# A change to a kernel

A Trainium2 kernel in Tile. Each change is traced through the code before it is run; then its result is given, and at the end why.

## The inputs

From the reference program:

~~~python
D_MODEL = 1024
BATCH = 1
SEQ = 128
DEPTH = 2
DEC_BATCH = 1
DEC_SEQ = 1024
PAST_LEN = 256
GRID_W = 64
GROUP_W = D_MODEL // 4
HEAD_DIM = 64
MLA_HEADS = GROUP_W // HEAD_DIM
MLA_NOPE = 64
MLA_ROPE = 32
MLA_VDIM = HEAD_DIM
MLA_KV_RANK = 128
MLA_QK = MLA_NOPE + MLA_ROPE
SWA_HEADS = GROUP_W // HEAD_DIM
SWA_KV_HEADS = 2
SWA_HD = HEAD_DIM
SWA_WINDOW = 128
SWA_BLOCK = 128
GDN_HEADS = GROUP_W // HEAD_DIM
GDN_DK = HEAD_DIM
GDN_DV = HEAD_DIM
GDN_CONV = 3
GDN_CHUNK = 64
HY_WIDTH = GROUP_W
HY_ORDER = 2
HY_CONV = 3
HY_BANDS = 8
HY_EMB = 1 + 2 * HY_BANDS
HY_FF = 64
D_FF = 4 * D_MODEL
Q_BLOCK = 128
ROPE_BASE = 10000.0
EPS = 1e-6
F32 = jnp.float32
IN_SIZES = (MLA_HEADS * MLA_QK, MLA_KV_RANK, MLA_ROPE,
            SWA_HEADS * SWA_HD, SWA_KV_HEADS * SWA_HD, SWA_KV_HEADS * SWA_HD,
            GDN_HEADS * (2 * GDN_DK + GDN_DV), GDN_HEADS * GDN_DV, 2 * GDN_HEADS, 2 * GDN_HEADS,
            (HY_ORDER + 1) * HY_WIDTH)
IN_COLS = sum(IN_SIZES)
~~~

## The kernel

This version passes the check below. Parts that the changes do not touch are left out, as marked.

~~~python
import contextlib
import itertools
import math
import numpy as np
import concourse.bass as bass
import concourse.bacc as bacc
import concourse.tile as tile
from concourse import mybir
from concourse.bass_utils import run_bass_kernel_spmd
F32 = mybir.dt.float32
F32R = mybir.dt.float32r
I32 = mybir.dt.int32
# ... lines 13 to 17 left out
DEPTH = 2
T = 1152
NT = 9
EPS = 1e-6
BIG = 1.0e30
# ... lines 23 to 26 left out
PL = 4
AT = 2
NCH = ((0, 384), (384, 384), (768, 384))
def shape_constants():
    f = np.float32
    c = {}
    c["ident"] = np.eye(128, dtype=f)
    i = np.arange(128)
    same = (i[:, None] // 64) == (i[None, :] // 64)
    c["tri"] = np.concatenate([same & (i[:, None] <= i[None, :]), same & (i[:, None] >= i[None, :]),
# ... lines 37 to 43 stand in the diff
    def angles(dim):
        n = dim // 4
        inv = (f(10000.0) ** (-np.arange(n, dtype=f) / f(n))).astype(f)
        t = np.arange(1024)
        a = np.concatenate([(t // 64).astype(f)[:, None] * inv, (t % 64).astype(f)[:, None] * inv], -1)
        return np.cos(a).astype(f), np.sin(a).astype(f)
    def rope_rows(dim):
        co, si = angles(dim)
        C = np.repeat(co, 2, 1).T
        S = np.repeat(si, 2, 1).T * np.where(np.arange(dim) % 2 == 0, -1.0, 1.0)[:, None]
        r = 128 // dim
        return np.tile(C, (r, 1)), np.tile(S, (r, 1))
    c["rope_a"] = np.stack(rope_rows(32), 0).astype(f)
    c["rope_b"] = np.stack(rope_rows(64), 0).astype(f)
    co, si = angles(32)
    C = np.repeat(co, 2, 1)
    S = np.repeat(si, 2, 1) * np.where(np.arange(32) % 2 == 0, -1.0, 1.0)[None, :]
    c["rope_k"] = np.stack([C, S], 0).reshape(2, 8, 128, 32).transpose(2, 0, 1, 3).astype(f)
    def feats(L):
        t = np.arange(L, dtype=f)
        w = (f(2.0 * math.pi) * t / f(L)).astype(f)
        bands = np.linspace(1e-4, 7, 8, dtype=f)
        a = (w[:, None] * bands).astype(f)
        return np.concatenate([(t / f(L - 1))[:, None], np.cos(a), -np.sin(a)], -1).T.astype(f)
    c["feats"] = np.concatenate([feats(1024), feats(128)], 1)
    dist = lambda L: -np.abs(np.arange(L) - L // 2).astype(f) / f(L / 2)
    c["ndist"] = np.concatenate([dist(1024).reshape(8, 128), dist(128).reshape(1, 128)], 0).T.astype(f)
    n2 = np.arange(128, dtype=np.float64)
# ... lines 72 to 78 left out
        dr, di = np.cos(th.T) * wgt, np.sin(th.T) * wgt
        iv += [dr, -di] + ([] if k1 in (0, 6) else [di, dr])
    c["fwd"] = np.stack(fw, 1).astype(f)
    c["inv"] = np.stack(iv, 1).astype(f)
    th = 2 * math.pi * np.outer(np.arange(128), np.arange(97)) / 192
    c["fwdp"] = np.stack([np.cos(th), -np.sin(th)], 1).astype(f)
    th = 2 * math.pi * np.outer(np.arange(97), np.arange(64, 192)) / 192
    wgt = np.where((np.arange(97) == 0) | (np.arange(97) == 96), 1.0, 2.0)[:, None] / 192
    c["invp"] = np.concatenate([np.stack([np.cos(th) * wgt, -np.sin(th) * wgt], 1), np.zeros((31, 2, 128))], 0).astype(f)
    return {k: np.ascontiguousarray(v) for k, v in c.items()}
def cols_in(w_in):
    o = {}
    p = 0
    for n, s in (("mq", 384), ("ckv", 128), ("kpe", 32), ("sq", 256), ("sk", 128), ("sv", 128),
                 ("gqkv", 768), ("gz", 256), ("ga", 8), ("gb", 8), ("hu", 768)):
        o[n] = np.arange(p, p + s)
# ... lines 95 to 101 left out
    B = np.concatenate([o["ga"], o["gb"], o["kpe"]])
    wa = w_in[:, :, np.concatenate(A)].reshape(DEPTH, 8, 128, 22, 128).transpose(0, 3, 2, 1, 4)
    wb = w_in[:, :, B].reshape(DEPTH, 8, 128, 48).transpose(0, 2, 1, 3)
    return wa, wb
def layouts(inp):
    a = {k: np.asarray(v) for k, v in inp.items()}
    o = {}
    o["x"] = np.concatenate([a["x_sample"][0], a["x_prompt"][0]], 0)
    o["cond"] = np.stack([a["c"][0], a["c_ctx"]], 0).reshape(2, 8, 128).transpose(2, 1, 0)
# ... lines 111 to 131 left out
    o["g_norm"] = np.concatenate([a["gdn_norm"]] * 2, 1)[:, :, None]
# ... lines 133 to 136 left out
    o["hy_pp"] = np.stack([a["hy_b1"], a["hy_freq"][:, 0], a["hy_b2"], a["hy_freq"][:, 1]], -1)
# ... lines 138 to 140 left out
def bc(ap, n):
    return ap.unsqueeze(len(ap.shape)).broadcast_to(list(ap.shape) + [n])
class Trunk:
    def __init__(self, tc, I, O, dbg=None, stop=None):
        self.tc, self.nc, self.I, self.O = tc, tc.nc, I, O
# ... lines 146 to 150 left out
    def nm(self, s):
        self.n += 1
        return f"{s}_{self.n}"
    def W(self, shape=(T,), dt=F32, name="w", tag=None):
        tag = tag or self.small
        return self.pw[tag].tile([128] + list(shape), dt, tag=tag, name=self.nm(name))
    def H(self, shape=(512,), dt=F32, name="h", tag="H"):
        return self.pw[tag].tile([128] + list(shape), dt, tag=tag, name=self.nm(name))
    def P(self, shape=(512,), name="ps", tag="P"):
        if tag == "Q":
            self.turn = 1 - self.turn
            tag = "QO"[self.turn]
            tag = "q" if tag == "Q" else "O"
        elif tag == "S":
            tag = "q"
        return self.pp[tag].tile([128] + list(shape), F32, tag=tag, name=self.nm(name))
    def S(self, shape, name, bufs=2, dt=F32, p=128):
        return self.psm.tile([p] + list(shape), dt, tag=name, name=self.nm(name), bufs=bufs)
    def C(self, shape, name, src=None):
        t = self.pc.tile([128] + list(shape), F32, tag=name, name=name)
        if src is not None:
            self.nc.sync.dma_start(out=t, in_=src)
        return t
    def dram(self, shape, name):
        return self.pd.tile(list(shape), F32, tag=name, name=name)
# ... lines 176 to 178 left out
    def mm(self, out, l, r, start=True, stop=True):
        self.last = self.nc.tensor.matmul(out, l, r, start=start, stop=stop, skip_group_check=True)
# ... lines 181 to 192 left out
    def lo_of(self, lo, x, hi):
        self.nc.vector.tensor_tensor(out=lo, in0=x, in1=hi.bitcast(F32), op=ALU.subtract)
        return lo
    def load_rows(self, src, name, tag):
        hi = self.W((1024,), F32R, name + "h", tag[0])
        lo = self.W((1024,), F32R, name + "l", tag[1])
        for q in (slice(0, 512), slice(512, 1024)):
            st = self.H(name=name, tag="T")
            self.nc.sync.dma_start(out=st, in_=src[:, q])
            self.nc.scalar.copy(out=hi[:, q], in_=st)
            self.lo_of(lo[:, q], st, hi[:, q])
        return hi, lo
    def load_cols(self, src, name):
        parts = []
        for q in range(2):
# ... lines 208 to 210 left out
            self.nc.scalar.copy(out=hi, in_=st)
            parts.append((hi, self.lo_of(self.H((4, 128), F32R, name + "l", "L"), st, hi)))
        return lambda k: [x[:, k % 4] for x in parts[k // 4]]
    def bcs(self, ap, shape):
        while len(ap.shape) < len(shape):
            ap = ap.unsqueeze(1)
        return ap.broadcast_to(list(shape))
    def rsqrt_small(self, out, ss, scale, eps=EPS, gs=False):
        V = self.nc.vector
        n = math.prod(ss.shape[1:])
        if n <= 2:
            V.tensor_scalar(out=out, in0=ss, scalar1=scale, scalar2=eps, op0=ALU.mult, op1=ALU.add)
# ... lines 223 to 225 left out
        V.tensor_scalar(out=y, in0=ss, scalar1=scale, scalar2=eps, op0=ALU.mult, op1=ALU.add)
        V.tensor_scalar(out=g.bitcast(I32), in0=y.bitcast(I32), scalar1=-0.5, scalar2=1597463007.0, op0=ALU.mult, op1=ALU.add)
# ... lines 228 to 238 left out
    def exp_small(self, out, x, gs=False):
        V = self.nc.vector
        t, k, a, r = (self.like(x, c, gs) for c in "tkar")
        M, hi = 1.5 * 2 ** 23, 0.693359375
        V.tensor_scalar(out=t, in0=x, scalar1=-87.0, scalar2=88.0, op0=ALU.max, op1=ALU.min)
        V.tensor_scalar(out=k, in0=t, scalar1=1.0 / math.log(2.0), scalar2=M, op0=ALU.mult, op1=ALU.add)
        V.tensor_scalar(out=k, in0=k, scalar1=M, scalar2=None, op0=ALU.subtract)
        V.scalar_tensor_tensor(out=r, in0=k, scalar=-hi, in1=t, op0=ALU.mult, op1=ALU.add)
        V.scalar_tensor_tensor(out=r, in0=k, scalar=hi - math.log(2.0), in1=r, op0=ALU.mult, op1=ALU.add)
        V.tensor_scalar(out=k.bitcast(I32), in0=k, scalar1=127.0, scalar2=8388608.0, op0=ALU.add, op1=ALU.mult)
        V.tensor_scalar(out=a, in0=r, scalar1=1.0 / 5040, scalar2=None, op0=ALU.mult)
        for n in (720.0, 120.0, 24.0, 6.0, 2.0, 1.0):
            V.scalar_tensor_tensor(out=a, in0=a, scalar=1.0 / n, in1=r, op0=ALU.add, op1=ALU.mult)
        V.scalar_tensor_tensor(out=out, in0=a, scalar=1.0, in1=k, op0=ALU.add, op1=ALU.mult)
    def build(self):
        tc, nc = self.tc, self.nc
        with tc.tile_pool(name="dram", bufs=1, space=bass.MemoryType.DRAM) as self.pd, \
# ... lines 256 to 259 left out
            self.pw = {n: pool(n, k) for n, k in (("A", 12), ("B", 12), ("C", 5), ("D", 4), ("T", 4), ("L", 8), ("H", 6))}
# ... lines 261 to 266 left out
    def consts(self):
        I, nc = self.I, self.nc
        cond = self.C((8, 2), "condraw", I["cond"])
        self.cst = self.C((8, 32), "cst")
        nc.vector.memset(self.cst, 0.0)
        nc.scalar.activation(out=self.cst[:, :, 0:2], in_=cond, func=AF.Silu)
        self.ident = self.C((128,), "ident", I["ident"])
        self.mhalf = self.C((1,), "mhalf")
        nc.vector.memset(self.mhalf, -0.5)
        self.mod = [self.C((3, 8, 2, 2), f"mod{l}") for l in range(DEPTH)]
        self.AB = [self.C((2, 8, 2), f"ab{l}") for l in range(DEPTH)]
        self.gvec = {}
        self.bada = [self.C((48,), "bada0", I["b_ada"][0])]
        self.gvec["g_pre_mix", 0] = self.C((8,), "g_pre_mix0", I["g_pre_mix"][0])
    def scratch(self):
        self.fscr = self.dram((128, T), "fscr")
        self.hscr = self.dram((DEPTH, 2, 7, 128, 512), "hscr")
        self.hpscr = self.dram((DEPTH, 97, 2, 512), "hpscr")
# ... lines 285 to 291 stand in the diff
        self.kscr = self.dram((DEPTH, 2, 2, 128, 1408), "kscr")
        self.krscr = self.dram((DEPTH, 2, 32, 1408), "krscr")
        self.vascr = self.dram((DEPTH, 4, 11, 128, 128), "vascr")
        self.qscr = self.dram((DEPTH, 2, 2, 128, T), "qscr")
        self.qrscr = self.dram((DEPTH, 2, 128, T), "qrscr")
        self.skscr = self.dram((DEPTH, 2, 128, 1408), "skscr")
        self.svscr = self.dram((DEPTH, 2, 11, 128, 128), "svscr")
        self.sqscr = self.dram((DEPTH, 2, 2, 128, T), "sqscr")
        self.mscr = self.dram((DEPTH, 8, 2048), "mscr")
# ... lines 301 to 307 stand in the diff
        self.grow = self.dram((DEPTH, 2, 2, 8, 128), "grow")
    def late_consts(self):
        I, nc = self.I, self.nc
        for n in ("g_pre_mix", "g_post_mix", "g_pre_mlp", "g_post_mlp"):
            for l in range(DEPTH):
                if (n, l) not in self.gvec:
                    self.gvec[n, l] = self.C((8,), f"{n}{l}", I[n][l])
        self.bada.append(self.C((48,), "bada1", I["b_ada"][1]))
        self.krow = self.dram((1, 1408), "krowd")
# ... lines 317 to 319 left out
        nc.scalar.copy(out=kr[0:32], in_=st[0:32])
        nc.sync.dma_start(out=self.krow.rearrange("o (p c) -> (o p) c", p=32), in_=kr[0:32, 0:44].bitcast(F32))
    def ada(self, l, g, tag="T"):
        nc = self.nc
        ps = self.P(name="ada")
        for kt in range(8):
            for h in range(4):
                w = self.H(name="wada", tag=tag[h % len(tag)])
                i = nc.sync.dma_start(out=w, in_=self.I["w_ada"][l, kt, :, g * 2048 + h * 512:g * 2048 + (h + 1) * 512])
                self.mm(ps[32 * h:32 * h + 32, :], self.cst[:, kt], w, kt == 0, kt == 7)
# ... lines 330 to 332 left out
        row = self.H(name="adarow")
        nc.scalar.copy(out=row, in_=ps)
# ... lines 335 to 337 left out
        for half in range(2):
            o = self.mod[l][:, g, half * 4:half * 4 + 4]
            b = self.bada[l].rearrange("p (g s h b) -> p g s h b", g=3, s=2, h=2)[:, g, :, half].rearrange("p s b -> p b s")
            nc.vector.tensor_tensor(out=o, in0=pt[:, :, :, half, 0:2], in1=bc(b, 2), op=ALU.add)
# ... lines 342 to 350 left out
    def gate_rows(self, l, which):
# ... lines 352 to 358 left out
        nc.scalar.copy(out=r[:16], in_=pt[:16])
        nc.sync.dma_start(out=self.grow[l, which].rearrange("c k d -> (c k) d"), in_=r[:16])
    def gate_tile(self, l, which, cond, tag):
        src = self.grow[l, which, cond].rearrange("k d -> (k d)").unsqueeze(0).broadcast_to([128, 1024])
        t = [self.H(name="gate", tag=tag) if tag in "TLH" else None for _ in range(2)]
# ... lines 364 to 379 left out
    def rows(self, x):
        r = self.rstd_of(x, "pre")
        self.nc.scalar.activation(out=x[0], in_=x[0], func=AF.Copy, scale=r)
        self.nc.vector.tensor_scalar(out=x[1], in0=x[1], scalar1=r, scalar2=None, op0=ALU.mult)
        return x
    def norm_transpose(self, tags, A, B, psum="Q"):
# ... lines 386 to 388 left out
        def group(g, xs):
            o = 384 * g
            sl = slice(o, o + 384)
            for k in range(8):
# ... lines 393 to 396 left out
                for c, a, b in ((0, 0, 384 if g < 2 else 256), (1, 256, 384)):
                    if c == 0 or g == 2:
                        nc.scalar.activation(out=h[:, a:b], in_=pt[:, a:b], func=AF.Identity,
                                             bias=B[:, k, c:c + 1], scale=A[:, k, c:c + 1])
                nc.vector.tensor_copy(out=hi[k][:, sl], in_=h[:, :384])
                E = nc.gpsimd if k % PL == PL - 1 else nc.vector
                E.tensor_tensor(out=lo[k][:, sl], in0=h[:, :384], in1=hi[k][:, sl].bitcast(F32), op=ALU.subtract)
# ... lines 404 to 412 left out
    def proj_tile(self, l, j, hi, lo, sink, w=None):
        w = w or self.load_cols(self.I["wa"][l, j], "wa")
        for a, n in NCH:
# ... lines 416 to 418 left out
            sink(ps[:, :n], slice(a, a + n))
# ... lines 420 to 432 left out
        self.nc.scalar.copy(out=hi, in_=ps)
        self.nc.vector.tensor_tensor(out=lo, in0=ps, in1=hi.bitcast(F32), op=ALU.subtract)
    def rope_rows(self, x, tab, c):
        nc = self.nc
        C, S, sh = (self.H(name=n) for n in ("rC", "rS", "rsh"))
# ... lines 438 to 443 left out
    def mla_keys(self, l, gab, ckv):
        nc, I = self.nc, self.I
        V = nc.vector
# ... lines 447 to 461 left out
        cc = w[:, 864:1120].rearrange("p (t c) -> p t c", t=2)
        V.tensor_copy(out=kp[:, 10], in_=gab[:, 8, 16:48])
# ... lines 464 to 482 left out
        for m0, mn in ((0, 4), (4, 4), (8, 3)):
# ... lines 484 to 514 left out
        nc, I = self.nc, self.I
# ... lines 516 to 522 left out
        for m0, mn in ((0, 4), (4, 4), (8, 1)):
# ... lines 524 to 544 left out
    def weigh(self, ps, n, scale, V, po, first, last, sub=None, tag=None):
# ... lines 546 to 549 left out
        nc.scalar.copy(out=eh[:, :n], in_=e[:, :n])
        self.lo_of(el[:, :n], e[:, :n], eh[:, :n])
        for v, (dst, cols) in zip(V, sub or [(po[:, :n], slice(0, n))]):
# ... lines 553 to 564 left out
    def finish(self, parts, outs, wait=(3, 5)):
# ... lines 566 to 594 left out
        self.nc.scalar.copy(out=t[a], in_=po[b])
# ... lines 596 to 601 left out
        nc.scalar.copy(out=r[:n], in_=pt[:n])
# ... lines 603 to 607 left out
    def mla_prep(self, l, h):
        nc = self.nc
        tag = self.gdn_tag if h == 2 else self.big
        Q = [self.W(dt=F32R, name="Q", tag=tag) for _ in range(2)]
        K = [self.W(dt=F32R, name="K", tag=tag) for _ in range(2)]
        V = self.W((9, 128), F32R, name="VA", tag=tag)
        E = self.H((128,), F32R, name="vE")
# ... lines 615 to 644 left out
        self.row = nc.sync.dma_start(out=Q[0][96:97, 0:1024].bitcast(F32), in_=self.mscr[l, h:h + 1, 0:1024])
        yield
    def mla_main(self, l, h, job):
        Q, K, V, E = job
        o = self.H(name="o")
        parts = []
        for b in range(2):
            q = [x[:, 512 * b:512 * b + 512] for x in Q]
            po = self.P(name="O", tag="O")
# ... lines 654 to 671 left out
    def mla_prompt(self, l):
        nc = self.nc
        s = slice(1024, T)
        Q, K = (self.W((2, 4, 128), F32R, name=n, tag=self.big) for n in "QK")
        Q, K = ([x[:, i] for i in range(2)] for x in (Q, K))
        V = self.H((4, 128), F32R, name="V")
# ... lines 678 to 698 left out
        po = self.P((4, 128), name="O")
# ... lines 700 to 729 left out
        nc.scalar.copy(out=pm, in_=st)
        return pm
    def swa_prep(self, l, g, sk, pm):
        nc, I = self.nc, self.I
        V = nc.vector
# ... lines 735 to 737 left out
        VA = tile("sVA")
        Q2 = [x[:, 0:1024].rearrange("p (i c) -> p i c", i=2) for x in qt]
        Q, QL = Q2[:2], Q2[2:]
        E = [x[:, 1024:T] for x in qt[:3]]
# ... lines 742 to 763 left out
        for t in range(8):
            m0, m1 = max(t - 1, 0), min(t + 2, 8)
# ... lines 766 to 781 left out
        V.tensor_tensor(out=mx[:, 0], in0=mx[:, 0], in1=mx[:, 1], op=ALU.max)
# ... lines 783 to 788 left out
    def swa_main(self, l, g, job):
        nc, I = self.nc, self.I
        K, K1, Q, QL, VA, E, pm, es = job
        for B2 in range(2):
            parts = []
            o = self.H(name="o")
            for B in (2 * B2, 2 * B2 + 1):
                c0 = (B % 2) * 256
                po = self.P((2, 256), name="sO", tag="O")
# ... lines 798 to 800 left out
                for ki, (m, q0, n) in enumerate(keys):
                    a, b, v = (x[:, m * 128:m * 128 + 128] if m < 9 else E[i] for i, x in ((0, K), (2, K1), (1, VA)))
                    qs = slice(c0 + q0, c0 + q0 + n)
# ... lines 804 to 826 left out
    def swa_prompt(self, l, sk):
        nc, I = self.nc, self.I
        s = slice(1024, T)
        KV = self.W((6, 128), F32R, name="spK", tag=self.big)
        K, V = KV[:, 0:4], KV[:, 4:6]
        Q2 = self.W((2, 4, 128), F32R, name="spQ", tag=self.big)
        Q, QL = Q2[:, 0], Q2[:, 1]
# ... lines 834 to 855 left out
        po = self.P((4, 128), name="sO")
# ... lines 857 to 860 left out
        e = self.weigh(ps.rearrange("p h c -> p (h c)"), 512, 0.125, [V[:, g] for g in range(2)], None, True, True,
                       [(po[:, 2 * g:2 * g + 2], slice(256 * g, 256 * g + 256)) for g in range(2)])
        yield
        o = self.H(name="o")
        self.fold(po.rearrange("p h c -> p (h c)"), o, 0)
        self.finish([(o, e, es)], [(self.oscr[l, 2:4, :, s].rearrange("k (a r) c -> r (k a) c", a=2), o[:64].rearrange("r (h c) -> r h c", h=4))])
        yield
    def attention(self, l, first):
# ... lines 869 to 876 left out
        while "other" not in self.done:
            yield AT
        next(preps[1])
        yield from first
        for i in range(6):
            next(preps[i + 2], None)
            main = self.mla_main(l, i, self.job[i]) if i < 4 else self.swa_main(l, i - 4, self.job[i])
            for _ in weave([(main, 1), (preps[i + 1], PR)] + ([(beside[i], 0.3)] if i in beside else [])):
                yield AT
# ... lines 886 to 888 left out
    def gdn_shared(self, l, gab, tag):
        nc, I = self.nc, self.I
        al = self.S((8,), "al", 1)
        db = self.S((8,), "db", 1)
        with self.tc.issue_after(self.lead.ins):
            nc.sync.dma_start(out=al, in_=I["a_log"][l].broadcast_to([128, 8]))
            nc.sync.dma_start(out=db, in_=I["dt_bias"][l].broadcast_to([128, 8]))
        ea = self.S((8,), "ea", 1)
        self.exp_small(ea, al)
        mid = lambda v: v.unsqueeze(1).broadcast_to([128, 9, 8])
        V = nc.vector
        tmp = self.W((6, 9, 8), name="gsh", tag=tag)
        z, na, u, t, r, w = (tmp[:, i] for i in range(6))
        g = self.S((9, 8), "gg", 1)
        be = self.S((9, 8), "gbe", 1)
        V.tensor_tensor(out=z, in0=gab[:, :, 0:8], in1=mid(db), op=ALU.add)
        V.tensor_scalar(out=na, in0=z, scalar1=-1.0, scalar2=None, op0=ALU.mult)
        V.tensor_tensor(out=na, in0=na, in1=z, op=ALU.min)
        self.exp_small(u, na)
        V.tensor_scalar(out=r, in0=u, scalar1=2.0, scalar2=None, op0=ALU.add)
        V.reciprocal(out=r, in_=r)
        V.tensor_tensor(out=t, in0=u, in1=r, op=ALU.mult)
        V.tensor_tensor(out=w, in0=t, in1=t, op=ALU.mult)
        V.tensor_scalar(out=r, in0=w, scalar1=2.0 / 17.0, scalar2=2.0 / 15.0, op0=ALU.mult, op1=ALU.add)
# ... lines 913 to 915 left out
        V.tensor_tensor(out=r, in0=r, in1=t, op=ALU.mult)
        V.scalar_tensor_tensor(out=z, in0=z, scalar=0.0, in1=r, op0=ALU.max, op1=ALU.add)
        V.scalar_tensor_tensor(out=g, in0=z, scalar=-1.0, in1=mid(ea), op0=ALU.mult, op1=ALU.mult)
        nb = na
        V.tensor_scalar(out=nb, in0=gab[:, :, 8:16], scalar1=-1.0, scalar2=None, op0=ALU.mult)
        self.exp_small(be, nb)
        V.tensor_scalar(out=be, in0=be, scalar1=1.0, scalar2=None, op0=ALU.add)
        V.reciprocal(out=be, in_=be)
        return g.rearrange("p m (d h) -> p m d h", d=2), be.rearrange("p m (d h) -> p m d h", d=2)
    def to_tok(self, src, dst=None, sq=None, tag="Q"):
        nc = self.nc
        for m0, mn in ((0, 4), (4, 4), (8, 1)):
            pt = self.P((4, 128), "tt", tag)
            for j in range(mn):
                self.tr(pt[:, j], src[:, (m0 + j) * 128:(m0 + j + 1) * 128])
            if dst is not None:
                nc.scalar.copy(out=dst[:, m0:m0 + mn], in_=pt[:, :mn])
            if sq is not None:
                nc.scalar.activation(out=sq[:, m0:m0 + mn], in_=pt[:, :mn], func=AF.Square)
    def gdn_prep(self, l, p, g, be, tag):
        nc, I = self.nc, self.I
        V = nc.vector
        W = lambda name, shape=(9, 2, 64): self.W(shape, name=name, tag=tag)
        small = lambda n: self.S((9, 2, 2), n, 2)
        hs = slice(2 * p, 2 * p + 2)
        g = g[:, :, :, hs]
        fl = lambda t: t.rearrange("p m h d -> p m (h d)")
        half = lambda i: slice(64 * i, 64 * i + 64)
        groups = ((0, 4), (4, 4), (8, 1))
        kT, vT, qT = (W(n, (T,)) for n in ("kT", "vT", "qT"))
        for x, j in ((kT, 2 + p), (vT, 4 + p), (qT, p)):
# ... lines 947 to 950 left out
        V.tensor_reduce(out=ssq[:, 0], in_=sq, axis=AX.X, op=ALU.add)
        self.to_tok(qT, None, fl(sq))
        V.tensor_reduce(out=ssq[:, 1], in_=sq, axis=AX.X, op=ALU.add)
        self.to_tok(vT, fl(vtok))
        yield
        rr = self.S((2, 9, 2), "rr", 2)
        self.rsqrt_small(rr, ssq, 1.0, gs=True)
        rk = rr[:, 0]
        rkb = rk.unsqueeze(2).broadcast_to([128, 9, 2, 2])
        beta = small("beta")
        V.tensor_copy(out=beta, in_=be[:, :, :, hs])
        pd = self.P((3, 9, 4), "dec", "Q")
        gc = small("gcp")
        V.tensor_copy(out=gc, in_=g)
        pdv = pd.rearrange("p k m (d h) -> p k m d h", d=2)
        for k in range(2):
            self.mm(pdv[:, 0, :, k], self.tri[:, 128 * k:128 * k + 128], gc[:, :, k])
            self.mm(pdv[:, 1 + k], self.tri[:, 256 + k:257 + k].broadcast_to([128, 128]), gc)
        d = small("dcol")
        V.tensor_copy(out=d, in_=pdv[:, 0])
        rowt = self.S((2, 2, 9, 2), "rows", 1)
        rows = rowt.rearrange("p k d m h -> p k m d h")
        V.tensor_copy(out=rows[:, 0], in_=d)
# ... lines 974 to 979 stand in the diff
        nc.scalar.copy(out=rs[:72], in_=pr[:72])
        rscr = self.dram((2, 2, 9, 2, 128), f"rscr{l}{p}")
        nc.sync.dma_start(out=rscr.rearrange("k d m h t -> (k d m h) t"), in_=rs[:72])
        ekd = small("ekd")
        V.tensor_tensor(out=ekd, in0=eo, in1=rows[:, 1], op=ALU.mult)
        ekt = small("ekt")
        for a in range(2):
            V.tensor_tensor(out=ekt[half(a)], in0=pdv[half(a), 1 + a], in1=d[half(a)], op=ALU.subtract)
        self.exp_small(ekt, ekt, True)
        V.tensor_tensor(out=ekt, in0=ekt, in1=rkb, op=ALU.mult)
        tl = self.S((9, 2, 2), "tl", 2)
        for h in range(2):
            V.tensor_copy(out=tl[half(h)].rearrange("p m a d -> p a m d"), in_=pdv[half(h), 1:3, :, :, h])
        self.exp_small(tl, tl, True)
        yield
        KK, KQ = W("KK"), W("KQ")
        for m0, mn in groups:
            for h in range(2):
                pk = self.P((4, 2, 64), "kk", "Q")
                r = half(h)
                for mi in range(mn):
                    for a in range(2):
                        c = slice((m0 + mi) * 128 + a * 64, (m0 + mi) * 128 + a * 64 + 64)
                        self.mm(pk[half(a), mi, 0], kT[r, c], kT[r, c])
                        self.mm(pk[half(a), mi, 1], kT[r, c], qT[r, c])
                for kind, t in ((0, KK), (1, KQ)):
                    V.tensor_tensor(out=t[:, m0:m0 + mn, h], in0=pk[:, :mn, kind], in1=bc(rk[:, m0:m0 + mn, h], 64), op=ALU.mult)
        yield
        AQ, AT = [], []
# ... lines 1009 to 1015 stand in the diff
                t = W("Q")
                for a in range(2):
                    src = rscr[kind, dr, :, :, half(a)].rearrange("m h t -> (m h) t").unsqueeze(0).broadcast_to([64, 18, 64])
                    nc.sync.dma_start(out=t[half(a)].rearrange("p m h c -> p (m h) c"), in_=src)
                R.append(t)
            V.tensor_tensor(out=R[0], in0=R[0], in1=M1, op=ALU.add)
            nc.scalar.activation(out=R[0], in_=R[0], func=AF.Exp)
            V.tensor_tensor(out=R[1], in0=R[1], in1=KK, op=ALU.mult)
            V.tensor_tensor(out=R[1], in0=R[1], in1=R[0], op=ALU.mult)
            for a in range(2):
                for b in range(2):
                    r0 = a * 64 + b * 32
                    nc.sync.dma_start(out=ascr[dr, a, b].rearrange("q s c -> s q c"),
                                      in_=R[1][r0:r0 + 32, :, :, b * 32:b * 32 + 32].rearrange("p m h c -> p (m h) c"))
            V.tensor_tensor(out=R[0], in0=R[0], in1=KQ, op=ALU.mult)
            AQ.append(R[0])
            AT.append(R[1])
# ... lines 1033 to 1064 stand in the diff
            nc.gpsimd.memset(NT, 0.0)
            for a in range(2):
                for b in range(2):
# ... lines 1068 to 1077 stand in the diff
                pg = self.P((9, 32), "G", "Q")
                for m in range(9):
                    for dr in range(2):
                        ab, bb = dr * 32, 32 - dr * 32
                        for a in range(2):
                            ra = slice(a * 64 + ab, a * 64 + ab + 32)
                            rb = slice(a * 64 + bb, a * 64 + bb + 32)
                            if st == 0:
                                self.mm(pg[rb, m], AT[dr][ra, m, h, bb:bb + 32], NaT[ra, m, h])
                            else:
                                self.mm(pg[ra, m], G[rb, h, m], NTm[dr][rb, m, h, bb:bb + 32])
                if st == 0:
                    V.tensor_copy(out=G[:, h], in_=pg[:, :9])
                else:
                    for dr in range(2):
                        for a in range(2):
                            ra = slice(a * 64 + dr * 32, a * 64 + dr * 32 + 32)
                            bb = 32 - dr * 32
                            nc.scalar.activation(out=NTm[dr][ra, :, h, bb:bb + 32], in_=pg[ra, :9], func=AF.Copy, scale=-1.0)
            yield
        WT = []
        for dr in range(2):
            kd = W("kd")
            nc.gpsimd.tensor_tensor(out=kd, in0=ktok, in1=bc(ekd[:, :, dr], 64), op=ALU.mult)
            wt = W("WT", (9, 128))
            for a in range(2):
                for m0, mn in ((0, 8), (8, 1)):
                    pw = self.P((8, 64), "wt", "Q")
                    for mi in range(mn):
                        for h in range(2):
                            self.mm(pw[half(h), mi], kd[half(a), m0 + mi, h], NTm[dr][half(a), m0 + mi, h])
                    nc.scalar.activation(out=wt[:, m0:m0 + mn, half(a)], in_=pw[:, :mn], func=AF.Copy, scale=-1.0)
            WT.append(wt)
            yield
        UV = [W("UV", (9, 128)) for _ in range(2)]
        for dr in range(2):
            vb = W("vb")
            nc.gpsimd.tensor_tensor(out=vb, in0=vtok, in1=bc(beta[:, :, dr], 64), op=ALU.mult)
            for m0, mn in groups:
                pu = self.P((4, 2, 64), "uv", "Q")
                for mi in range(mn):
                    for a in range(2):
                        for h in range(2):
                            self.mm(pu[half(a), mi if dr == 0 else mn - 1 - mi, h], NTm[dr][half(a), m0 + mi, h], vb[half(a), m0 + mi, h])
                i0 = m0 if dr == 0 or m0 == 8 else 8 - m0 - mn
                for a in range(2):
                    nc.scalar.copy(out=UV[a ^ dr][half(a), i0:i0 + mn], in_=pu[half(a), :mn].rearrange("p m h c -> p m (h c)"))
            yield
        kt = []
        for dr in range(2):
# ... lines 1128 to 1134 stand in the diff
                    nc.sync.dma_start(out=self.sscr[l, dr, :, :, i].rearrange("m p c -> p m c"), in_=t)
                nc.sync.dma_start(out=self.suscr[l, :, :, dr].rearrange("m p c -> p m c"), in_=UV[dr])
        yield
    def gdn_scan(self, l, tag):
        nc, I = self.nc, self.I
        V = nc.vector
        W = lambda name, shape=(9, 2, 64): self.W(shape, name=name, tag=tag)
        half = lambda i: slice(64 * i, 64 * i + 64)
        P = self.pair
        qT = [W("qT", (T,)), P[1]["qT"]]
        nc.sync.dma_start(out=qT[0], in_=self.gscr[l, 0])
        spans, part = {}, {}
        for base, nch in ((0, 16), (16, 2)):
            Sp = self.S((2, 2, 2, 64), "St%d" % base, 1)
# ... lines 1149 to 1163 left out
        def scan(base, i):
            Sp, nch = spans[base]
            St, S2 = Sp[:, i % 2], Sp[:, 1 - i % 2]
            s = base + i
            E = part[s // 2]
            ch = [(dr, n // 2, n % 2, half(n % 2)) for dr, n in ((0, s), (1, base + nch - 1 - i))]
            def op(p, k, dr, m):
                if p == 0:
                    j = 384 * dr + 128 * ("WT", "kt", "AQ").index(k)
                    return E[:, j:j + 128]
                t = P[1][k][dr][:, m]
                return t if k == "WT" else t.rearrange("p h c -> p (h c)")
            dec = self.S((2, 2, 64), "sdec", 1)
# ... lines 1177 to 1215 stand in the diff
            scan(0, i)
            if i < 2:
                scan(16, i)
            if i % 2 == 0 and i < 14:
                load(i // 2 + 1)
            yield
        for p in range(2):
            for dr in range(2):
                nc.sync.dma_start(out=self.O["n_st"][0, l, dr, 2 * p:2 * p + 2].rearrange("h k v -> (h k) v"),
                                  in_=spans[16][0][:, 0, dr, p])
        gn = self.S((1,), "gnrm", 2)
# ... lines 1227 to 1238 stand in the diff
            sq = W("sq")
            nc.scalar.activation(out=sq, in_=o, func=AF.Square)
            ss = self.S((9, 2), "oss", 1)
            V.tensor_reduce(out=ss, in_=sq, axis=AX.X, op=ALU.add)
            c2 = self.S((9, 2), "oc2", 1)
            V.tensor_tensor(out=c2, in0=rq, in1=rq, op=ALU.mult)
            V.scalar_tensor_tensor(out=ss, in0=ss, scalar=1.0 / 64.0, in1=c2, op0=ALU.mult, op1=ALU.mult)
            f = self.S((9, 2), "of", 1)
            self.rsqrt_small(f, ss, 1.0 / 64.0, gs=True)
            V.scalar_tensor_tensor(out=f, in0=rq, scalar=0.125, in1=f, op0=ALU.mult, op1=ALU.mult)
# ... lines 1249 to 1251 left out
            for m0, mn in ((0, 4), (4, 4), (8, 1)):
                pt = self.P((4, 128), "oT", "Q")
                for j in range(mn):
                    self.tr(pt[:, j], o[:, m0 + j].rearrange("p h d -> p (h d)"))
                c = slice(m0 * 128, (m0 + mn) * 128)
                V.scalar_tensor_tensor(out=gz[:, c], in0=pt[:, :mn].rearrange("p m t -> p (m t)"), scalar=gn, in1=gz[:, c],
# ... lines 1258 to 1261 left out
    def dft_mats(self, name, tag):
        out = []
        for q in range(3):
            t = self.W((8, 128), name=name, tag=tag)
            self.nc.sync.dma_start(out=t, in_=self.I[name][:, 8 * q:8 * q + 8])
            out.append(t)
        return lambda b: out[b // 8][:, b % 8]
    def dft12(self, S0, S1, tag):
        nc = self.nc
        V = nc.vector
# ... lines 1272 to 1276 left out
        ad, sb = ALU.add, ALU.subtract
# ... lines 1278 to 1314 left out
    def hy_sines(self, tag):
        nc, I = self.nc, self.I
        V = nc.vector
# ... lines 1318 to 1322 left out
        for l in range(DEPTH):
            q = slice(64 * l, 64 * l + 64)
            for dst, src in ((w1[:17, q], I["hy_w1"][l]), (w2[q, q], I["hy_w2"][l]), (pp[q], I["hy_pp"][l])):
                nc.sync.dma_start(out=dst, in_=src)
        for st, w in ((0, w1[:17]), (1, w2)):
            a = self.W(name="hya", tag=tag)
            for c0, n in NCH:
                ps = self.P(name="hy")
                self.mm(ps[:, :n], w, h[:w.shape[0], c0:c0 + n])
                V.tensor_scalar(out=a[:, c0:c0 + n], in0=ps[:, :n], scalar1=pp[:, 2 * st:2 * st + 1],
# ... lines 1333 to 1336 left out
            V.tensor_scalar(out=k, in0=k, scalar1=M, scalar2=None, op0=ALU.subtract)
# ... lines 1338 to 1344 left out
    def hy_filters(self, l, h, mats, big, psum):
        nc, I = self.nc, self.I
        V = nc.vector
        p = slice(64 * l, 64 * l + 64)
# ... lines 1349 to 1353 left out
        for dst, src in ((dec, I["hy_decay"][l].broadcast_to([128, 512])), (nd, I["ndist"]),
                         (w3[p], I["hy_w3"][l]), (fp, I["fwdp"])):
# ... lines 1356 to 1360 left out
        for o in range(2):
            q = slice(256 * o, 256 * o + 256)
            S = [self.W((4, 256), name="hS", tag=big) for _ in range(2)]
# ... lines 1364 to 1384 left out
        V.tensor_tensor(out=hp[64:65], in0=hp[64:65], in1=b[64:65], op=ALU.add)
# ... lines 1386 to 1393 left out
    def long_conv(self, l, o, S, fwd, inv, ahead):
        nc = self.nc
        V = nc.vector
# ... lines 1397 to 1399 left out
        for i, k1 in enumerate((0, 6, 3, 1, 5, 2, 4)):
            H = self.H((2, 256), name="Hs")
# ... lines 1402 to 1432 left out
        nc.scalar.copy(out=e0[:, 0], in_=ps[:, 1])
# ... lines 1434 to 1452 left out
        ap, am, cc, dd = (f1[:, i] for i in range(4))
# ... lines 1454 to 1484 left out
    def prompt_conv(self, l, o, v, hp, fwdp, invp):
        nc = self.nc
        V = nc.vector
# ... lines 1488 to 1491 left out
        H = hp[:97, :, 256 * o:256 * o + 256]
        V.tensor_tensor(out=t[:97, 0:2], in0=ps[:97], in1=H, op=ALU.mult)
        V.tensor_tensor(out=t[:97, 2], in0=ps[:97, 0], in1=H[:, 1], op=ALU.mult)
        V.tensor_tensor(out=t[:97, 3], in0=ps[:97, 1], in1=H[:, 0], op=ALU.mult)
        y = self.W((2, 256), name="py", tag=self.big)
        V.tensor_tensor(out=y[:97, 0], in0=t[:97, 0], in1=t[:97, 1], op=ALU.subtract)
        V.tensor_tensor(out=y[:97, 1], in0=t[:97, 2], in1=t[:97, 3], op=ALU.add)
        po = self.P((256,), name="py", tag="P")
# ... lines 1500 to 1502 left out
    def hyena(self, l, oT, ahead):
# ... lines 1504 to 1523 left out
        for o in range(2):
            conv = self.long_conv(l, o, cur, fwd, inv, ahead)
            for i, t in enumerate(conv):
                if i == 1:
                    po = self.prompt_conv(l, o, z, hp, fwdp, invp)
# ... lines 1529 to 1536 left out
        for _ in range(24):
            ahead()
        for c in range(2):
            q = slice(128 * c, 128 * c + 128)
            for m0, src in ((0, cur[0]), (4, cur[1]), (8, z.unsqueeze(1))):
                mn = 4 if m0 < 8 else 1
# ... lines 1543 to 1549 left out
        for m0, mn in ((0, 4), (4, 4), (8, 1)):
# ... lines 1551 to 1575 left out
    def post(self, halves, x, gate, out=None):
        nc = self.nc
        r = self.rstd_of(halves, "post")
        for n in range(2):
            tmp = out[n] if out else self.H(name="ptmp")
# ... lines 1581 to 1635 left out
        nc.scalar.copy(out=w[0], in_=st)
        self.lo_of(w[1], st, w[0])
        return w, self.load_cols(self.I["wa"][l, 2], "wa")
    def proj_first(self, l, hi, lo, w):
# ... lines 1640 to 1645 left out
        def step(q):
# ... lines 1647 to 1665 left out
        self.nc.scalar.copy(out=h, in_=x)
        return h, self.lo_of(self.W(dt=F32R, name="pl"), x, h)
    def proj_gdn(self, l, hi, lo, tiles, gcw, first=None):
# ... lines 1669 to 1689 left out
        nc, I = self.nc, self.I
# ... lines 1691 to 1738 left out
        after = iter(())
# ... lines 1740 to 1773 left out
        for _ in weave(gens):
            pass
    def layer(self, l):
        I, nc = self.I, self.nc
# ... lines 1778 to 1816 left out
        step, end = self.proj_first(l, hi, lo, w)
        for q in range(3):
            rows = xs[3 * q:3 * q + 3] if l == 0 else [self.rows(self.tail(t)) for t in range(3 * q, 3 * q + 3)]
# ... lines 1820 to 1872 left out
        A, B = self.pre_scale(l, 1)
# ... lines 1874 to 1938 left out
def kernel(**inputs):
# ... lines 1940 to 1942 left out
    I = {k: nc.dram_tensor("in_" + k, v.shape, mybir.dt.from_np(v.dtype), kind="ExternalInput").ap()
         for k, v in arrays.items()}
    O = {k: nc.dram_tensor("out_" + k, s, F32, kind="ExternalOutput").ap() for k, s in OUTS}
# ... lines 1946 to 1949 left out
~~~

## The check

Each version is built for the chip and then run in the instruction-level simulator with its race detector on. The run must end, and the outputs must be finite and agree with the reference within bounds. A version can fail by a data race, a semaphore race, a deadlock, NaN or inf, wrong values, a read of memory that it has not written, or a refusal by the build. The simulator fills memory that was never written with NaN and refuses most reads of bytes that still belong to an earlier tile. Tile gives a tile its slot at its first write; tiles of one tag take their slots in the order in which the code first writes them, while other ready work may be reordered; a deadlock over slots is found when the kernel is built. The race detector takes semaphore waits and drains, with what follows from them, as order. Queue order serves between TensorE's matmuls and transposes, except in the row-tile case below; on another engine it does not order a compute instruction's write after an earlier compute instruction's read, whatever the distance. It also counts as data races, when nothing orders them, two engines on one PSUM bank and 32-partition quadrant, reads included; two matmuls from different row tiles of one tiling mode into one bank and quadrant; and two Pool instructions in which different Q7 cores both read or both write the same 16 partitions, the cores being counted from each operand's start partition. A wait on an engine's compute instruction covers its earlier compute instructions. Most reads of SBUF or PSUM bytes last written under another tensor's name are refused, padding included.

## Change 1, to the kernel above

~~~diff
--- before.py
+++ after.py
@@ -37,7 +37,9 @@
                                i[:, None] < 64, i[:, None] >= 64], 1).astype(f)
     s = i[:, None] % 64
     cc = np.arange(64)[None, :]
-    c["gmask"] = np.stack([np.where(cc >= s, 0.0, -BIG), np.where(cc <= s, 0.0, -BIG)], 1).astype(f)
+    r, e = i[:, None] % 32, np.arange(32)[None, :]
+    off = [(r >= 16) & (e < 16), (r < 16) & (e >= 16)]
+    c["gmask"] = np.stack([np.concatenate([np.where(k, 0.0, -BIG), o], 1) for k, o in zip((cc >= s, cc <= s), off)], 1).astype(f)
     j = np.arange(128)[None, :]
     q = i[:, None]
     c["pmask"] = np.stack([np.eye(128), np.where(j >= q, 0.0, -BIG), np.zeros((128, 128)), np.where(j <= q, 0.0, -BIG)], 1).astype(f)
@@ -285,7 +287,7 @@
     def more_consts(self):
         I, nc = self.I, self.nc
         self.tri = self.C((258,), "tri", I["tri"])
-        self.gmask = self.C((2, 64), "gmask", I["gmask"])
+        self.gmask = self.C((2, 96), "gmask", I["gmask"])
         self.ones = self.C((1,), "ones")
         nc.vector.memset(self.ones, 1.0)
         self.xres = self.dram((T, D), "xres")
@@ -301,7 +303,7 @@
         self.gscr = self.dram((DEPTH, 6, 128, T), "gscr")
         self.uscr = self.dram((DEPTH, 3, 9, 128, 256), "uscr")
         self.sscr = self.dram((DEPTH, 2, 9, 128, 3, 128), "sscr")
-        self.goscr = self.dram((DEPTH, 2, 128, 9, 128), "goscr")
+        self.goscr = self.dram((DEPTH, 2, 2, 128, 9, 128), "goscr")
         self.suscr = self.dram((DEPTH, 9, 128, 2, 128), "suscr")
         self.zscr = self.dram((DEPTH, 2, 128, T), "zscr")
         self.oscr = self.dram((DEPTH, 8, 128, T), "oscr")
@@ -974,6 +976,11 @@
         V.tensor_tensor(out=rows[:, 1], in0=beta, in1=rkb, op=ALU.mult)
         eo = small("eo")
         self.exp_small(eo, d, True)
+        eos = self.S((2, 9, 2), "eos", 2)
+        for a in range(2):
+            nc.gpsimd.tensor_copy(out=eos[half(a), a], in_=eo[half(a), :, 0])
+            for m in range(9):
+                nc.gpsimd.tensor_copy(out=eos[half(a), 1 - a, 7 - m if m < 8 else 8], in_=eo[half(a), m, 1])
         pr = self.P((128,), "rowT", "Q")
         self.tr(pr[:72], rowt.rearrange("p k d m h -> p (k d m h)"))
         rs = self.S((128,), "rowS", 1)
@@ -1009,7 +1016,7 @@
         ascr = self.dram((2, 2, 2, 18, 32, 32), f"ascr{l}{p}")
         for dr in range(2):
             M1 = W("M1")
-            nc.gpsimd.tensor_tensor(out=M1, in0=self.gmask[:, dr].unsqueeze(1).unsqueeze(1).broadcast_to([128, 9, 2, 64]),
+            nc.gpsimd.tensor_tensor(out=M1, in0=self.gmask[:, dr, 0:64].unsqueeze(1).unsqueeze(1).broadcast_to([128, 9, 2, 64]),
                                     in1=bc(d[:, :, dr], 64), op=ALU.subtract)
             R = []
             for kind in range(2):
@@ -1033,32 +1040,35 @@
             yield
         nscr = self.dram((2, 2, 2, 2, 18, 32, 32), f"nscr{l}{p}")
         U, N = [], []
+        blocks = lambda t: t[:72].rearrange("p (e x) -> p e x", e=2)[:, :, 0:512].rearrange("p e (r c) -> p e r c", c=32)[:, :, :, 0:16]
         for dr in range(2):
-            U.append(W("U", (32, 32)))
-            nc.sync.dma_start(out=U[dr][:72].rearrange("p s c -> p (s c)"), in_=ascr[dr].rearrange("a b q s c -> (a b q) (s c)"))
-            N.append(W("N", (32, 32)))
+            U.append(W("U", (1056,)))
+            nc.sync.dma_start(out=U[dr][:72, 0:1024], in_=ascr[dr].rearrange("a b q s c -> (a b q) (s c)"))
+            N.append(W("N", (1056,)))
             nc.gpsimd.memset(N[dr][:72], 0.0)
-            nc.gpsimd.memset(N[dr][:72].rearrange("p r c -> p (r c)")[:, 0:1024:33], 1.0)
-        tmp = W("tmp", (2, 256))
-        for step in range(31):
+            nc.gpsimd.memset(N[dr][:72, 0:1024:33], 1.0)
+        UB, NB = [blocks(t) for t in U], [blocks(t) for t in N]
+        tmp = W("tmp", (2, 128))
+        for step in range(15):
             for dr in range(2):
-                j = step if dr == 0 else 31 - step
-                r0, r1, i0, i1 = (0, j + 1, j + 1, 32) if dr == 0 else (j, 32, 0, j)
+                j = step if dr == 0 else 15 - step
+                r0, r1, i0, i1 = (0, j + 1, j + 1, 16) if dr == 0 else (j, 16, 0, j)
                 nr, ni = r1 - r0, i1 - i0
-                tv = tmp[:72, dr, :nr * ni].rearrange("p (r i) -> p r i", i=ni)
+                tv = tmp[:72, dr, :2 * nr * ni].rearrange("p (e r i) -> p e r i", e=2, i=ni)
                 E = V if dr == 0 else nc.gpsimd
-                E.tensor_tensor(out=tv, in0=N[dr][:72, r0:r1, j:j + 1].broadcast_to([72, nr, ni]),
-                                in1=U[dr][:72, j:j + 1, i0:i1].broadcast_to([72, nr, ni]), op=ALU.mult)
-                E.tensor_tensor(out=N[dr][:72, r0:r1, i0:i1], in0=N[dr][:72, r0:r1, i0:i1], in1=tv, op=ALU.subtract)
+                E.tensor_tensor(out=tv, in0=NB[dr][:, :, r0:r1, j:j + 1].broadcast_to([72, 2, nr, ni]),
+                                in1=UB[dr][:, :, j:j + 1, i0:i1].broadcast_to([72, 2, nr, ni]), op=ALU.mult)
+                E.tensor_tensor(out=NB[dr][:, :, r0:r1, i0:i1], in0=NB[dr][:, :, r0:r1, i0:i1], in1=tv, op=ALU.subtract)
             if step % 4 == 3:
                 yield
         for dr in range(2):
             Tb = W("Tb", (32, 32))
-            nc.scalar.copy(out=Tb[:72], in_=N[dr][:72].rearrange("p r c -> p c r"))
-            nc.sync.dma_start(out=nscr[dr, 0].rearrange("a b q s c -> (a b q) (s c)"), in_=N[dr][:72].rearrange("p r c -> p (r c)"))
+            nc.scalar.copy(out=Tb[:72], in_=N[dr][:72, 0:1024].rearrange("p (r c) -> p c r", c=32))
+            nc.sync.dma_start(out=nscr[dr, 0].rearrange("a b q s c -> (a b q) (s c)"), in_=N[dr][:72, 0:1024])
             nc.sync.dma_start(out=nscr[dr, 1].rearrange("a b q s c -> (a b q) (s c)"), in_=Tb[:72].rearrange("p r c -> p (r c)"))
         X = W("NaTG", (2, 9, 2, 32))
         NaT, G = X[:, 0], X[:, 1].rearrange("p m h c -> p h m c")
+        ND, G1 = W("NdT", (2, 9, 2, 32)), W("G1", (2, 2, 9, 32))
         NTm = []
         for dr in range(2):
             NT = W("NT")
@@ -1068,10 +1078,36 @@
                     r0 = a * 64 + b * 32
                     nc.sync.dma_start(out=NT[r0:r0 + 32, :, :, b * 32:b * 32 + 32].rearrange("p m h c -> p (m h) c"),
                                       in_=nscr[dr, 0, a, b].rearrange("q s c -> s q c"))
-                r0 = a * 64 + dr * 32
-                nc.sync.dma_start(out=NaT[r0:r0 + 32].rearrange("p m h c -> p (m h) c"),
-                                  in_=nscr[dr, 1, a, dr].rearrange("q s c -> s q c"))
+                    for dst in [ND[:, dr]] + ([NaT] if b == dr else []):
+                        nc.sync.dma_start(out=dst[r0:r0 + 32].rearrange("p m h c -> p (m h) c"),
+                                          in_=nscr[dr, 1, a, b].rearrange("q s c -> s q c"))
             NTm.append(NT)
+        yield
+        quarters = [(slice(32 * i, 32 * i + 32), 32 * (i % 2), 32 * (i % 2) + 32) for i in range(4)]
+        for dr in range(2):
+            for h in range(2):
+                pg = self.P((9, 32), "G", "Q")
+                for m in range(9):
+                    for r, c0, c1 in quarters:
+                        self.mm(pg[r, m], AT[dr][r, m, h, c0:c1], ND[r, dr, m, h])
+                V.tensor_tensor(out=G1[:, dr, h], in0=pg[:, :9], in1=self.gmask[:, dr, 64:96].unsqueeze(1).broadcast_to([128, 9, 32]), op=ALU.mult)
+        yield
+        for h in range(2):
+            pg = self.P((9, 32), "G", "Q")
+            for m in range(9):
+                for r, c0, c1 in quarters:
+                    dr = c0 // 32
+                    self.mm(pg[r, m], NTm[dr][r, m, h, c0:c1], G1[r, dr, h, m])
+            V.tensor_tensor(out=NaT[:, :, h], in0=NaT[:, :, h], in1=pg[:, :9], op=ALU.subtract)
+        for dr in range(2):
+            for h in range(2):
+                for m0, mn in ((0, 5), (5, 4)):
+                    pg = self.P((5, 64), "G", "Q")
+                    for mi in range(mn):
+                        for r, c0, c1 in quarters:
+                            self.mm(pg[r, mi], G1[r, dr, h, m0 + mi], NTm[dr][r, m0 + mi, h])
+                    nt = NTm[dr][:, m0:m0 + mn, h]
+                    V.tensor_tensor(out=nt, in0=nt, in1=pg[:, :mn], op=ALU.subtract)
         yield
         for st in range(2):
             for h in range(2):
@@ -1128,7 +1164,7 @@
             t = W("kt")
             nc.gpsimd.tensor_tensor(out=t, in0=ktok, in1=bc(ekt[:, :, dr], 64), op=ALU.mult)
             kt.append(t)
-        self.pair[p] = dict(WT=WT, UV=UV, kt=kt, AQ=AQ, qT=qT, tl=tl, eo=eo, q2=rr[:, 1])
+        self.pair[p] = dict(WT=WT, UV=UV, kt=kt, AQ=AQ, qT=qT, tl=tl, eo=eos, q2=rr[:, 1])
         if p == 0:
             for dr in range(2):
                 for i, t in enumerate((WT[dr], fl(kt[dr]), fl(AQ[dr]))):
@@ -1177,39 +1213,38 @@
             for dr, m, a, ra in ch:
                 for p in range(2):
                     nc.scalar.activation(out=dec[:, dr, p], in_=St[:, dr, p], func=AF.Copy, scale=P[p]["tl"][:, m, a, dr:dr + 1])
-            pu = [self.P((2, 3, 64), "u", "Q") for _ in range(2)]
-            for k in range(2):
+            pw, po = self.P((2, 2, 64), "u", "Q"), self.P((2, 2, 2, 64), "o", "Q")
+            for k, dst in ((0, pw), (1, po[:, 0])):
                 for p in range(2):
                     for dr, m, a, ra in ch:
                         for h in range(2):
                             w = op(p, "WT", dr, m)[half(h), ra] if k == 0 else qT[p][half(h), m * 128 + 64 * a:m * 128 + 64 * a + 64]
-                            self.mm(pu[h][ra, p, k], w, St[half(h), dr, p], k == 0 and p == 0, k == 1)
+                            self.mm(dst[ra, p, h], w, St[half(h), dr, p], p == 0 and h == 0, True)
+            uv = [E[:, 768 + 128 * (s % 2):896 + 128 * (s % 2)], P[1]["UV"][s % 2][:, s // 2]]
             u = self.S((2, 2, 64), "u", 1)
-            for h in range(2):
-                for p in range(2):
-                    uv = E[:, 768 + 128 * (s % 2):896 + 128 * (s % 2)] if p == 0 else P[1]["UV"][s % 2][:, s // 2]
-                    V.tensor_tensor(out=u[:, h, p], in0=pu[h][:, p, 0], in1=uv[:, half(h)], op=ALU.add)
+            for p in range(2):
+                V.tensor_tensor(out=u[:, p], in0=pw[:, p], in1=uv[p].rearrange("p (h d) -> p h d", h=2), op=ALU.add)
             for dr, m, a, ra in ch:
                 ds = self.P((2, 64), "dS", "Q")
                 for p in range(2):
                     for h in range(2):
-                        self.mm(ds[half(h), p], op(p, "kt", dr, m)[ra, half(h)], u[ra, h, p], p == 0, p == 1)
+                        self.mm(ds[half(h), p], op(p, "kt", dr, m)[ra, half(h)], u[ra, p, h], p == 0, p == 1)
                 V.tensor_tensor(out=S2[:, dr], in0=dec[:, dr], in1=ds, op=ALU.add)
             for p in range(2):
                 for dr, m, a, ra in ch:
                     for h in range(2):
-                        self.mm(pu[h][ra, p, 2], op(p, "AQ", dr, m)[ra, half(h)], u[ra, h, p], False, True)
-            for dr, m, a, ra in ch:
+                        self.mm(po[ra, 1, p, h], op(p, "AQ", dr, m)[ra, half(h)], u[ra, p, h], False, True)
+            for p in range(2):
                 for h in range(2):
-                    for p in range(2):
-                        t = op(0, "AQ", dr, m)[ra, half(h)] if p == 0 else P[1]["AQ"][dr][ra, m, h]
-                        qs, au = pu[h][ra, p, 1], pu[h][ra, p, 2]
-                        eo = P[p]["eo"][ra, m, dr, h:h + 1]
-                        nc.scalar.activation(out=t, in_=qs, func=AF.Copy, scale=eo)
-                        V.tensor_tensor(out=t, in0=t, in1=au, op=ALU.add)
+                    nc.scalar.activation(out=uv[p][:, half(h)], in_=po[:, 0, p, h], func=AF.Copy, scale=P[p]["eo"][:, s % 2, s // 2, h:h + 1])
+                V.tensor_tensor(out=uv[p], in0=uv[p], in1=po[:, 1, p].rearrange("p h d -> p (h d)"), op=ALU.add)
             if i % 2:
-                for dr, m, a, ra in ch:
-                    nc.sync.dma_start(out=self.goscr[l, dr, :, m], in_=op(0, "AQ", dr, m))
+                for p in range(2):
+                    for e in range(2):
+                        o = E[:, 768 + 128 * e:896 + 128 * e] if p == 0 else P[1]["UV"][e][:, s // 2]
+                        for dr, m, a, ra in ch:
+                            rows = half(e ^ dr)
+                            nc.sync.dma_start(out=self.goscr[l, p, dr, rows, m], in_=o[rows])
         load(8)
         load(0)
         for i in range(16):
@@ -1227,12 +1262,9 @@
         with self.tc.issue_after(self.lead.ins):
             nc.sync.dma_start(out=gn, in_=I["g_norm"][l])
         for p in range(2):
-            if p == 0:
-                a = [W("o") for _ in range(2)]
-                for dr in range(2):
-                    nc.sync.dma_start(out=a[dr].rearrange("p m h d -> p m (h d)"), in_=self.goscr[l, dr])
-            else:
-                a = P[1]["AQ"]
+            a = [W("o") for _ in range(2)]
+            for dr in range(2):
+                nc.sync.dma_start(out=a[dr].rearrange("p m h d -> p m (h d)"), in_=self.goscr[l, p, dr])
             o = a[0]
             nc.gpsimd.tensor_tensor(out=o, in0=o, in1=a[1], op=ALU.add)
             rq = P[p]["q2"]
~~~

### Trace

1. Hunks in order.
- gmask: grows from (2,64) to (2,96); columns 64:96 hold a 0/1 mask of one off-diagonal 16x16 block.
- `more_consts`: tile `gmask` (2,96).
- `goscr`: gains a `p` dimension.
- `gdn_prep`: new `eos` (2,9,2), bufs 2, written by 20 Pool copies from `eo`.
- `M1` reads `gmask[:, dr, 0:64]`.
- Inversion: `U`, `N` become (1056,); 15 steps over two 16x16 blocks; `tmp` (2,128).
- New W tiles `ND`, `G1`.
- `ND` loaded from `nscr`; three new matmul groups into "Q" PSUM tiles `pg`, over `quarters`.
- `self.pair[p]` carries `eos`.
- `scan`: `pu[0]`, `pu[1]` replaced by `pw`, `po`; results written into `uv`; new `goscr` stores.
- Tail: both `p` reload from `goscr`.

2. gmask. Each entry concatenates (128,64) with (128,32), stacked to (128,2,96), equal to the tile. The boolean `o` is promoted to float. Shapes agree.

3. `eos` coverage. For half a: `eos[half(a), a]` gets all 9 m; `eos[half(a), 1-a, ...]` gets indices 7,6,...,0 for m = 0..7 and 8 for m = 8. All bytes are written. Scan check: s = 0, base 0: dr 0 has m = 0, a = 0; dr 1 has n = 15, m = 7, a = 1. `eo[:, 0, 0]` on half 0 is `eo[m=0, dr 0]`, on half 1 it is index 7-7 = 0 from m = 7, dr 1. Last, s = 17: dr 0 m = 8, a = 1; dr 1 n = 16, m = 8, a = 0; index 8 on both. Values match.

4. `eos` on Pool cores. Do different Q7 cores touch the same 16 partitions? Copies for a = 0 read and write partitions 0:64 from start 0; copies for a = 1 read and write 64:128 from start 64. Among these copies, each group is used under one start partition only. If `exp_small(eo, d, True)` places anything on Pool, the helper `like` is left out. The printed body issues on `V`, so `eo` is written by VectorE and Tile adds the wait.

5. Inversion. `blocks`: 1056 = 2 x 528; e = 1 begins at 528 = 16·32 + 16, element (16,16); 512 elements as 16 rows of 32, columns 0:16. Highest index 528 + 15·32 + 15 = 1023, inside the 0:1024 that the DMA fills for `U`. `N` is memset over all 1056. `tv`: nr + ni = 16 for dr 0 (j+1, 15-j), largest 2·8·8 = 128; dr 1 (16-j, j), also 128. `tmp` fits exactly. Operands have three free dims, partitions 0:72, both inputs starting in quadrant 0. Size 1056·4 = 4224 B, below the 4608 B of a (T,) tile, as are `ND` and `G1` at exactly 1152 floats.

6. Slots. `ND` and `G1` add two live tiles to `tag`. Live in that stretch as printed: qT, ktok, vtok, AQ x2, AT x2, X, ND, G1, NT x2 = 12, once N, U, Tb, kT, vT, KK, KQ are released. Pools A and B have 12 slots. The tag passed in and the allocation of `ktok`, `vtok`, `sq` are left out, so a slot deadlock cannot be settled from the printed lines; the count reaches 12 without exceeding it.

7. `ND` writes. For each dr, a, b, rows a·64 + b·32 .. +32 are loaded from `nscr[dr, 1, a, b]`, all four quarters; `NaT` gets b == dr, as before. `nscr` is fully stored from `N` and `Tb` above.

8. New `pg` matmuls. `pg` (9,32) is 1152 B, one bank. For quarter i both operands start at partition 32i and the output goes to partitions 32i:32i+32: row tile i, quadrant i. Four row tiles share the bank, each in its own quadrant, and every m uses the same pairing. The (5,64) tile is 1280 B, same pairing. Each matmul has `start=True`, single-shot on its own columns; the Trainium skill, PSUM page, states that this flag clears bits and keeps data. `NTm[dr][r, m, h]` is 64 columns wide; the off part is zero by `memset(NT, 0.0)`. No shared quadrant across row tiles.

9. Scan, old layout. `pu[h][ra, p, k]` took operands `w[half(h), ...]` and `St[half(h), ...]`: row tile 0 for h = 0, 64 for h = 1, K = 64, M = 64. Each h had its own PSUM tile, hence its own bank.

10. Scan, new layout. `self.mm(dst[ra, p, h], w, St[half(h), dr, p], p == 0 and h == 0, True)` with `dst = pw`, 1024 B, one bank. Trip s = 0, k = 0, p = 0, dr = 0, `ra` = 0:64:
- h = 0: operands at partitions 0:64, output `pw[0:64, 0, 0]`, quadrants 0 and 1.
- h = 1: operands at partitions 64:128, output `pw[0:64, 0, 1]`, same bank, quadrants 0 and 1.
Both are 64x64 tiles, issued back to back. Does anything order them? Both are TensorE matmuls on one tile, so they have TensorE queue order only. The Trainium skill, PSUM page, states that different row tiles may not access one bank at once, that software must synchronise them, and that this raised the collision error on trn2. The check denies queue order across row tiles and counts this pair as a data race. No other engine's instruction lies between them. The pair recurs for dr = 1 (`ra` = 64:128, quadrants 2 and 3), for p = 1, and for k = 1 into `po[:, 0]` (`po` is 2048 B, one bank), on every trip through s = 17. The separation that `pu[0]`, `pu[1]` gave is removed with them.

11. AQ matmuls. `po[ra, 1, p, h]` has operands at `ra`, so for `ra` = 0:64 row tile 0 writes quadrants 0 and 1 of the bank that row tile 64 wrote at k = 1, h = 1. These wait on `u` from VectorE, which waits on `pw` matmuls only; the k = 1 matmuls are later in the queue, so coverage depends on the `ds` chain and is not assured. `start=False` lands on columns whose bits were cleared by the p = 0, h = 0 start on each `ra`, so it overwrites; values hold.

12. `u`, `uv`, `goscr`. `u[:, p]` reads one PSUM input; `pw` is fully written since the two `ra` cover both halves. `uv[p]` is read for `u`, then overwritten by ScalarE, a tracked hazard. At odd i, slab e, rows `half(e ^ dr)`: s = 1, dr 0, m = 0, e = 0 stores rows 0:64 from step 0; dr 1, m = 7, e = 0 stores rows 64:128, a = 1 at step 0. Consistent; m = 0..8 are all stored for both p before the reload. The tail needs two more "o" tiles for p = 1, after the pair tiles are released.

13. Weighing. The build could stop first on slots (step 6), but the printed count does not exceed 12. Steps 2 to 5, 7, 8 and 12 close. Step 10 is present on every schedule, at the first scan step of layer 0: two row tiles into one bank and quadrant of `pw`. The forecast is a failure by that data race.

Verdict before the run: it fails with a data race (chance of passing: 6 in 100).

### Result

The version failed with a data race.

~~~text
PsumBankConflict: PSUM bank conflict (core 0): PE WRITE(o_756_5437) and the earlier PE WRITE(o_756_5437) both use PSUM bank 4, partitions 0-31, and nothing orders them: the earlier instruction is PE instruction #2902 and engine PE is only synchronized with PE instructions through #2868. PSUM collision: two Tensor Engine matmuls from different row tiles (stationary operands at SBUF partitions 0 and 64, tiling mode 64x64) write the same PSUM bank quadrant (partitions 0-63 and 0-63) without ordering. The PE array runs different row tiles of one tiling mode concurrently; on trn2 this is NRT error 1004 (PSUM_COLLISION) at 4 or more fp32 columns per matmul and silently wrong sums at 1-2 columns.
Prior Instruction I-5446 :  PE Matmult wait:S[DMAHW4_49]>=544 out=[dt.float32@o_756_5437_set:[[512, 64], [1, 64]]] in=[dt.float32@St0_750_5416_set:[[512, 64], [1, 64]], dt.float32@qT_749_5414_set:[[1152, 64], [1, 64]]] start_tensor_calc=True stop_tensor_calc=True tile_size=(64, 64) tile_position=(0, 0) 
Current Instruction I-5447 :  PE Matmult out=[dt.float32@o_756_5437_set+64:[[512, 64], [1, 64]]] in=[dt.float32@St0_750_5416_set+32768:[[512, 64], [1, 64]], dt.float32@qT_749_5414_set+73728:[[1152, 64], [1, 64]]] start_tensor_calc=False stop_tensor_calc=True tile_size=(64, 64) tile_position=(64, 0) 
~~~

## Trying a fix

Step 10 found this fault. The message reports its k = 1 pair: I-5446 from row tile 0 and I-5447 from row tile 64, both writing `po` (`o_756_5437`), bank 4. Each `h` needs its own bank for both products; two tiles supply that without a third allocation.

~~~diff
--- before.py
+++ after.py
@@ -1214,15 +1214,16 @@
                 for p in range(2):
                     nc.scalar.activation(out=dec[:, dr, p], in_=St[:, dr, p], func=AF.Copy, scale=P[p]["tl"][:, m, a, dr:dr + 1])
-            pw, po = self.P((2, 2, 64), "u", "Q"), self.P((2, 2, 2, 64), "o", "Q")
-            for k, dst in ((0, pw), (1, po[:, 0])):
+            pu = [self.P((3, 2, 64), "u", "Q") for _ in range(2)]
+            for k in range(2):
                 for p in range(2):
                     for dr, m, a, ra in ch:
                         for h in range(2):
                             w = op(p, "WT", dr, m)[half(h), ra] if k == 0 else qT[p][half(h), m * 128 + 64 * a:m * 128 + 64 * a + 64]
-                            self.mm(dst[ra, p, h], w, St[half(h), dr, p], p == 0 and h == 0, True)
+                            self.mm(pu[h][ra, k, p], w, St[half(h), dr, p], k == 0 and p == 0, k == 1)
             uv = [E[:, 768 + 128 * (s % 2):896 + 128 * (s % 2)], P[1]["UV"][s % 2][:, s // 2]]
             u = self.S((2, 2, 64), "u", 1)
             for p in range(2):
-                V.tensor_tensor(out=u[:, p], in0=pw[:, p], in1=uv[p].rearrange("p (h d) -> p h d", h=2), op=ALU.add)
+                for h in range(2):
+                    V.tensor_tensor(out=u[:, p, h], in0=pu[h][:, 0, p], in1=uv[p][:, half(h)], op=ALU.add)
             for dr, m, a, ra in ch:
                 ds = self.P((2, 64), "dS", "Q")
@@ -1234,9 +1235,9 @@
                 for dr, m, a, ra in ch:
                     for h in range(2):
-                        self.mm(po[ra, 1, p, h], op(p, "AQ", dr, m)[ra, half(h)], u[ra, p, h], False, True)
+                        self.mm(pu[h][ra, 2, p], op(p, "AQ", dr, m)[ra, half(h)], u[ra, p, h], False, True)
             for p in range(2):
                 for h in range(2):
-                    nc.scalar.activation(out=uv[p][:, half(h)], in_=po[:, 0, p, h], func=AF.Copy, scale=P[p]["eo"][:, s % 2, s // 2, h:h + 1])
-                V.tensor_tensor(out=uv[p], in0=uv[p], in1=po[:, 1, p].rearrange("p h d -> p (h d)"), op=ALU.add)
+                    nc.scalar.activation(out=uv[p][:, half(h)], in_=pu[h][:, 1, p], func=AF.Copy, scale=P[p]["eo"][:, s % 2, s // 2, h:h + 1])
+                    V.tensor_tensor(out=uv[p][:, half(h)], in0=uv[p][:, half(h)], in1=pu[h][:, 2, p], op=ALU.add)
             if i % 2:
                 for p in range(2):
~~~

Before `u`, each bank now receives one row tile. VectorE's read for `u` waits for all earlier writes to its bank, so the AQ matmuls, which read `u`, follow them even from the other row tile. Each tile takes 1536 bytes, and the count stays two. One start per bank and `ra` clears the bits. The remaining risk is a fault the stop hid, in the stores to `goscr`, the tail or the inversion's values; these recount as sound. Chance of passing: 84 in 100.

The patched version passed the check.

The pass confirms that splitting the tiles by `h` removes the race and that the check finds no further fault in the patched version; the patch also orders the pair that step 11 doubted, so the pass does not clear that pair in change 1. The patched version was not run on a chip. The patch cures the fault. It gives up the merging of both `h` in VectorE: four adds for `u` and four into `uv` per scan step, where change 1 had two and two. The rest of change 1 stays, proven only together with the patch.

## Why change 1 failed

The rule comes from the message and agrees with the Trainium skill, PSUM page: different row tiles of one tiling mode must not write one bank and quadrant without order. Before the change, `pu[h]` gave each `h` its own tile and so its own bank, and VectorE's read of that bank for `u` stood between the k = 1 writes and the AQ matmuls, which change row tile.

A chip would be harmed: at 64 columns the collision raises error 1004 (not run).

The trace in hindsight. Step 10 decided it and listed `po[:, 0]`.

Step 13 names only a "bank and quadrant of `pw`"; the message names `po`. Step 11, "the k = 1 matmuls are later in the queue", is likely false at s = 0, as no `pw` pair was reported first. Step 5 puts `ND` and `G1` "below the 4608 B"; 1152·4 = 4608, equal.

Steps 4 and 6 rested on left-out lines; the patched version keeps those lines and passes, which closes both doubts for the check. Step 11's possible second race in `po` is neither shown nor excluded, since the run stopped before it; the patched version orders that pair.

To carry over. When a change merges PSUM tiles, list for each matmul into the merged tile the start partition of its operands and its output quadrant. Two row tiles of one tiling mode that write one bank and quadrant need separate banks or quadrants, or a wait or an explicit drain that orders them.
